# A change to a kernel

A Trainium2 kernel in raw Bass. Each change is traced through the code before it is run; then its result is given, and at the end why.

## The inputs

From the reference program:

~~~python
D_MODEL = 1024
BATCH = 1
SEQ = 256
DEPTH = 1
DEC_BATCH = 8
DEC_SEQ = 1
PAST_LEN = 2048
PAGE_SIZE = 128
D_MIX = D_MODEL
HEAD_DIM = 64
D_ATTN = D_MIX // 2
N_HEADS = D_ATTN // HEAD_DIM
N_KV = 2
Q_PER_KV = N_HEADS // N_KV
D_KV = N_KV * HEAD_DIM
WINDOW = 128
BLOCK = WINDOW
D_SSM = D_MIX - D_ATTN
SSM_H = 16
SSM_G = D_SSM // SSM_H
SSM_P = 64
D_IN = D_ATTN + 2 * D_KV + D_SSM
DT_MIN = 0.001
DT_MAX = 0.1
N_EXPERTS = 32
TOP_K = 4
D_FF = D_MODEL
SWIGLU_LIMIT = 7.0
SWIGLU_ALPHA = 1.702
PLE_DIM = 256
EPS = 1e-5
kernel_name = 'hymba_s5_swa_sink_moe_ple_step'
~~~

The reference program's inputs, by name, type and shape:

~~~text
x_prompt: float32 [1, 256, 1024]
x_sample: float32 [8, 1, 1024]
cache_k_win: float32 [1, 8, 128, 2, 64]
cache_v_win: float32 [1, 8, 128, 2, 64]
state_ssm_re: float32 [1, 8, 32, 64]
state_ssm_im: float32 [1, 8, 32, 64]
p_prompt: float32 [1, 1, 256, 256]
p_sample: float32 [1, 8, 1, 256]
norm_mix: float32 [1, 1024]
w_in: float32 [1, 1024, 1280]
sinks: float32 [1, 8]
ssm_lam_re: float32 [1, 32, 64]
ssm_lam_im: float32 [1, 32, 64]
ssm_log_step: float32 [1, 32]
ssm_b_re: float32 [1, 32, 64, 16]
ssm_b_im: float32 [1, 32, 64, 16]
ssm_c_re: float32 [1, 32, 16, 64]
ssm_c_im: float32 [1, 32, 16, 64]
ssm_d: float32 [1, 32, 16]
w_glu: float32 [1, 512, 512]
b_glu: float32 [1, 512]
norm_attn_out: float32 [1, 512]
norm_ssm_out: float32 [1, 512]
w_out: float32 [1, 1024, 1024]
norm_ffn: float32 [1, 1024]
w_router: float32 [1, 1024, 32]
b_router: float32 [1, 32]
w_up: float32 [1, 32, 1024, 2048]
b_up: float32 [1, 32, 2048]
w_down: float32 [1, 32, 1024, 1024]
b_down: float32 [1, 32, 1024]
norm_ple: float32 [1, 1024]
w_ple_gate: float32 [1, 1024, 1024]
w_ple_proj: float32 [1, 256, 1024]
norm_final: float32 [1024]
~~~

## The kernel

This version passes the check below. Parts that the changes do not touch are left out, as marked.

~~~python
from contextlib import ExitStack
import numpy as np
import concourse.bass as bass
from concourse import mybir
F32 = mybir.dt.float32
I32 = mybir.dt.int32
U32 = mybir.dt.uint32
ALU = mybir.AluOpType
ACT = mybir.ActivationFunctionType
AX = mybir.AxisListType
P = 128
D = 1024
SEQ, NB = 256, 8
T = SEQ + NB
KD = D // P
HEADS, KV, HD = 8, 2, 64
# ... lines 17 to 23 left out
NE, TOPK, FF = 32, 4, 1024
# ... lines 25 to 29 left out
VISITS = T * TOPK // (C + 1)
CHUNKS = [(0, P), (P, P), (SEQ, NB)]
SLOPES = [2.0 ** (-8.0 * (h + 1.0) / HEADS) for h in range(HEADS)]
SCALE = HD ** -0.5
FAR = 1e30
K_ID, K_TRI, K_ONE = 0, P, 2 * P
K_DIST = 3 * P
K_SBIAS = K_DIST + 2 * P
K_PAR = K_SBIAS + WIN + 1
K_HALF = K_PAR + 2
K_SAME = K_HALF + 2
K_OWN = K_SAME + 64
K_IOTA = K_OWN + NB
K_NTH = K_IOTA + C
K_OF = K_NTH + NE
# ... lines 45 to 56 stand in the diff
    k = np.zeros((P, K_N), np.float32)
    i = np.arange(P)
    k[:, K_ID:K_ID + P] = np.eye(P)
    k[:, K_TRI:K_TRI + P] = i[:, None] < i[None]
    k[:, K_ONE:K_ONE + P] = 1.0
    dist = i[:, None] + WIN - np.arange(2 * P)[None]
    k[:, K_DIST:K_DIST + 2 * P] = np.where((dist >= 0) & (dist <= WIN), dist, FAR)
    r = np.arange(64)
    slope = np.asarray(SLOPES)[r % HEADS]
    k[:64, K_SBIAS:K_SBIAS + WIN + 1] = -slope[:, None] / SCALE * (WIN - np.arange(WIN + 1))[None]
    k[:, K_PAR] = (i // H) % 2 == 0
# ... lines 68 to 78 left out
def hybrid_layer(nc, A, O):
    ctx = ExitStack()
    with ctx:
# ... lines 82 to 85 left out
        ps = ctx.enter_context(nc.psum_tensor("ps", [P, 8, 512], F32))
# ... lines 87 to 89 left out
        w_in = up_flat[:, 0:KD * D_IN].rearrange("p (k n) -> p k n", k=KD)
# ... lines 91 to 101 left out
        ident = kst[:, K_ID:K_ID + P]
# ... lines 103 to 107 left out
        fa = sb("fa", [P, KD, T])
        fb = sb("fb", [P, KD, T])
        vecs = sb("vecs", [P, V_N])
        final_g = sb("final_g", [P, D])
        router = sb("router", [P, KD, NE])
# ... lines 113 to 124 left out
        R_N = 12100
        region = sb("region", [P, R_N])
        used = [0]
        def part(n):
            used[0] += n
            assert used[0] <= R_N, used[0]
            return region[:, used[0] - n:used[0]]
        proj = part(10 * T).rearrange("p (k t) -> p k t", k=10)
# ... lines 133 to 137 left out
        pt = part(16 * P).rearrange("p (k n) -> p k n", k=16)
# ... lines 139 to 148 left out
        rows = fb[:].rearrange("p a b -> p (a b)")[:, 0:16 * P]
        pt_flat = pt.rearrange("p k n -> p (k n)")
# ... lines 151 to 155 left out
        sc = n_flat[:, 0:2048].rearrange("p (h n) -> p h n", h=HEADS)
# ... lines 157 to 173 left out
        top_i = sb("top_i", [P, 3, 8], U32)
        pick = sb("pick", [P, 2, TOPK, NE])
        used[0] = 0
        b_up = part(2 * FF)
        one_hot = part(C)
        sel = part(3 * 2 * C).rearrange("p (c a s) -> p c a s", c=3, a=2)
        sel_g = part(3 * 2 * C).rearrange("p (c a s) -> p c a s", c=3, a=2)
        xe = part(KD * 2 * C).rearrange("p (k s) -> p k s", k=KD)
        g_lim = part(512)
        w_pp = region[:, used[0] - 512:used[0] - 512 + 2 * D].rearrange("p (k n) -> p k n", k=2)
        u_lim = part(512)
# ... lines 185 to 190 stand in the diff
        p_tok = part(3 * PLE).rearrange("p (c n) -> p c n", c=3)
        p_t = part(2 * T).rearrange("p (k t) -> p k t", k=2)
        logits = part(3 * NE).rearrange("p (c n) -> p c n", c=3)
        mask = part(3 * NE).rearrange("p (c n) -> p c n", c=3)
        sg_t = part(2 * T).rearrange("p (a t) -> p a t", a=2)
        sq = proj[:, 6:8]
        def bank(b, n=512, parts=P, first=0):
            return ps[first:first + parts, b, 0:n]
        def col(t, n):
            return t.unsqueeze(2).to_broadcast([t.shape[0], t.shape[1], n])
        (ld_x, ld_win, ld_wglu, ld_wout, ld_vec, ld_par, ld_b, ld_c, ld_x0, ld_sink, ld_cache,
         ld_router, ld_bup, ld_gate_w, ld_p) = (sem(n) for n in (
            "ld_x", "ld_win", "ld_wglu", "ld_wout", "ld_vec", "ld_par", "ld_b", "ld_c", "ld_x0",
            "ld_sink", "ld_cache", "ld_router", "ld_bup", "ld_gate_w", "ld_p"))
        up_in = [sem(f"up_in{k}") for k in range(UP)]
        dn_in = [sem(f"dn_in{k}") for k in range(DN)]
        dve_step, act_step, pool_step, dve_loop = (sem(n) for n in ("dve_step", "act_step", "pool_step", "dve_loop"))
        names = ("n_ready st_k q_ps glu_ps s5_free up_free mix_ps dn_free f_out st_y c_ready par_sb b_ready "
                 "rot_ready trig last_in region_free hot_rdy hid_ps vec_ps norm_scaled norm_ps par_rows par_ps "
# ... lines 210 to 216 stand in the diff
                 "sig_rdy vis_flag vis_pos vis_hot vis_ps v_rank").split()
        Z = {n: sem(n) for n in names}
        def complex_product(tt, chain, out, a, b, scratch):
            tt(scratch[0], a[1], b[1], ALU.mult)
            tt(out[0], a[0], b[0], ALU.mult)
            tt(scratch[1], a[1], b[0], ALU.mult)
            chain(tt(out[1], a[0], b[1], ALU.mult))
            tt(out[0], out[0], scratch[0], ALU.subtract)
            chain(tt(out[1], out[1], scratch[1], ALU.add))
        def power_square(eng, chain, base, n_, scratch):
            out = [rows[:, 8 * P + 32 * n_ + 16 * r:8 * P + 32 * n_ + 16 * r + 16] for r in range(2)]
# ... lines 228 to 257 left out
        def _(sp):
# ... lines 259 to 271 left out
            for k in range(0, KD, 2):
# ... lines 273 to 279 left out
            sp.dma_start(router[:], A["w_router"][0].rearrange("(k p) n -> p k n", p=P)).then_inc(ld_router, 16)
# ... lines 281 to 294 left out
            def embedding_loads():
# ... lines 296 to 300 left out
                sp.dma_start(w_pp, A["w_ple_proj"][0].rearrange("(k p) n -> p k n", p=P)).then_inc(ld_p, 16)
            up_w = A["w_up"][0].rearrange("e (k p) n -> e k p n", p=P)
            dn_w = A["w_down"][0].rearrange("e (s k p) n -> e s p k n", p=P, k=2)
            def expert(e, t, first=False):
# ... lines 305 to 313 left out
                for s in range(DN):
                    if first:
                        sp.wait_ge(Z["mix_ps"], KD)
# ... lines 317 to 335 left out
        def _(pool):
            n = [0]
            def chain(ins):
                n[0] += 1
                ins.then_inc(pool_step, 1)
                pool.wait_ge(pool_step, n[0])
# ... lines 342 to 380 left out
            def hot(e, t, first=False):
                if not first:
                    pool.wait_ge(Z["hid_ps"], t)
                nc.gpsimd.tensor_copy(one_hot, ident[:, bass.ds(e, 1)].to_broadcast([P, C])).then_inc(Z["hot_rdy"], 1)
# ... lines 385 to 389 left out
        def _(pe):
            mm, tr = nc.tensor.matmul, nc.tensor.transpose
            pe.wait_ge(ld_x, 64)
            pe.wait_ge(ld_vec, 16 * 7)
            tr(bank(7, V_N), rows[0:V_N, 0:P], ident[0:V_N, 0:V_N]).then_inc(Z["vec_ps"], 1)
            n = 0
            for c, (t0, nt) in enumerate(CHUNKS):
                pe.wait_ge(Z["norm_scaled"], c + 1)
                for half in range(2):
                    for k in range(4):
                        m = tr(ps[:, 2 * c + half, k * nt:(k + 1) * nt],
                               n_tok[0:nt, c, (4 * half + k) * P:(4 * half + k + 1) * P], ident[0:nt, 0:nt])
                    m.then_inc(Z["norm_ps"], 1)
            pe.wait_ge(Z["par_rows"], 1)
            for j in range(7):
                m = tr(ps[:, 6, j * ST:(j + 1) * ST], rows[0:ST, (2 + j) * P:(3 + j) * P], ident[0:ST, 0:ST])
            m.then_inc(Z["par_ps"], 1)
            def project(slot, b, lhs):
                for k in range(KD):
                    m = mm(bank(b, T), lhs(k), fa[:, k, :], start=(k == 0), stop=(k == KD - 1))
# ... lines 410 to 419 left out
            for r in range(2):
                for k in range(4):
                    m = tr(ps[:, 4 + r, k * P:(k + 1) * P], c_bd[:, r, k], ident)
# ... lines 423 to 425 left out
            for r in range(2):
                m = tr(ps[:, 6, r * P:(r + 1) * P], rows[:, (10 + r) * P:(11 + r) * P], ident)
# ... lines 428 to 431 left out
            for r in range(2):
                for k in range(4):
                    m = tr(ps[:, 4 + r, k * P:(k + 1) * P],
                           b_bd[:, r, 4 * k:4 * k + 4].rearrange("p a m -> p (a m)"), ident)
# ... lines 436 to 438 left out
            def drive(i):
# ... lines 440 to 445 left out
                for r in range(2):
                    m = mm(ps[:, i % 2, SEQ * r:SEQ * r + SEQ], b_t[r][rows_, c, :], proj[rows_, 6 + c, 0:SEQ],
                           start=True, stop=True)
                m.then_inc(Z["bu_ps"], 1)
            def drive_samples():
                pe.wait_ge(Z["us_sb"], 1)
                for r in range(2):
                    for c in range(4):
                        m = mm(ps[:, 7, (4 * r + c) * 32:(4 * r + c + 1) * 32], b_t[r][:, c, :],
                               u_spread[:, c].rearrange("p j b -> p (j b)"), start=True, stop=True)
                m.then_inc(Z["bus_ps"], 1)
            def read_out_samples():
                pe.wait_ge(Z["state_s"], 1)
                for i in range(ST):
                    c, j = divmod(i, 4)
                    for n_ in range(2):
                        m = mm(ps[32 * j:32 * j + 32, 7, NB * c:NB * c + NB], c_t[n_][:, c, 32 * j:32 * j + 32],
                               xs_new[:, n_, i, :], start=(n_ == 0), stop=(n_ == 1))
                m.then_inc(Z["ys_ps"], 1)
            def read_out(i):
# ... lines 466 to 472 left out
                for n_, (w, v) in enumerate(((0, rot_c[:, a, 0]), (1, rot_c[:, a, 1]), (2, rot_s[:, a, 1]),
                                            (1, rot_s[:, a, 0]))):
                    m = mm(out, c_t[w][:, c, cols], v, start=(n_ == 0), stop=(n_ == 3))
                m.then_inc(Z["y_rot"], 1)
            def project_q(c, b):
                for k in range(KD):
                    for n_ in range(KV):
                        h = 4 * n_ + c
                        m = mm(ps[64 * n_:64 * n_ + 64, b, 0:T], w_in[:, k, h * HD:(h + 1) * HD], fa[:, k, :],
                               start=(k == 0), stop=(k == KD - 1))
# ... lines 483 to 492 left out
            def kv_to_tokens():
                pe.wait_ge(Z["q_sb"], 6)
                pe.wait_ge(Z["ypre"], 1)
                for j, (slot, c) in enumerate(((5, 0), (5, 1), (4, 1))):
                    tr(ps[:, 7, j * P:(j + 1) * P], proj[:, slot, c * P:(c + 1) * P], ident)
                for j, slot in enumerate((4, 5)):
                    m = tr(ps[0:NB, 6, j * P:(j + 1) * P], proj[:, slot, SEQ:T], ident)
                m.then_inc(Z["tok_ps"], 1)
            def scores(b):
                K = P * (b + 1)
                def head(c, n_, bank_, at):
                    r = slice(64 * n_, 64 * n_ + 64)
                    return mm(ps[:, bank_, at * K:(at + 1) * K], proj[r, c, b * P:(b + 1) * P], proj[r, 4, 0:K],
# ... lines 506 to 514 left out
                        for n_ in range(KV):
                            m = head(c, n_, 5 + n_, c)
                    m.then_inc(Z["score_ps"], 1)
                    for n_ in range(KV):
                        if n_ == 0:
                            pe.wait_ge(Z["att_sb"], 1)
                        else:
                            pe.wait_ge(Z["score_read"], 2)
                        for c in (2, 3):
                            m = head(c, n_, (7, 5)[n_], c - 2)
                        m.then_inc(Z["score_ps"], 1)
            p_fills = [0]
# ... lines 527 to 545 stand in the diff
                               kv_tok[:, kc_, (h // 4) * HD:(h // 4 + 1) * HD], start=(kc_ == 0), stop=(kc_ == nk - 1))
                m.then_inc(Z["o_ps"], 1)
            def att_transposes(b):
                pe.wait_ge(Z["att_scaled"], b + 1)
                if b == 0:
                    pe.wait_ge(Z["score_read"], 4)
                for k in range(4):
                    m = tr(ps[:, 6, k * P:(k + 1) * P], att[:, b, k * P:(k + 1) * P], ident)
                m.then_inc(Z["att_ps"], 1)
            def cache_transposes():
                pe.wait_ge(ld_cache, 32)
                pe.wait_ge(Z["p_sb"], p_fills[0])
                for f, b_ in enumerate((5, 7)):
                    for q in range(4):
                        m = tr(ps[:, b_, q * P:(q + 1) * P], kc[:, 4 * f + q], ident)
                    m.then_inc(Z["kct_ps"], 1)
            def sample_scores():
                pe.wait_ge(Z["kct_sb"], 3)
                pe.wait_ge(Z["q_spread"], 1)
                for b_ in range(NB):
                    m = mm(ps[0:64, 5, 0:WIN + 1], spread[:, b_ * 64:(b_ + 1) * 64], kc_t[:, b_, :],
                           start=(b_ == 0), stop=(b_ == NB - 1))
                m.then_inc(Z["ssc_ps"], 1)
            def turn_sample_probs():
                pe.wait_ge(Z["s_expd"], 1)
                pe.wait_ge(Z["s_oready"], 1)
                tr(ps[:, 7, 0:64], s_sc[:, 0:WIN], ident[0:64, 0:64])
                tr(ps[0:NB, 7, 64:128], s_own[:], ident[0:64, 0:64]).then_inc(Z["s_pps"], 1)
            def sample_values():
                pe.wait_ge(Z["s_pspread"], 2)
                for b_ in range(NB):
                    mm(ps[0:64, 5, 0:P], spread[:, b_ * 64:(b_ + 1) * 64], vc[:, b_, :], start=(b_ == 0), stop=False)
                mm(ps[0:64, 5, 0:P], s_ownT[:], kv_new[:, 1, :], start=False, stop=True).then_inc(Z["s_ops"], 1)
            def sample_norm():
                pe.wait_ge(Z["s_ossq"], 1)
                mm(ps[0:64, 7, 0:1], kst[0:64, K_SAME:K_SAME + 64], s_small[0:64, 5:6], start=True, stop=True
                   ).then_inc(Z["s_gps"], 1)
            def turn_sample_outputs():
                pe.wait_ge(Z["s_onorm"], 1)
                tr(ps[:, 6, 0:64], s_o[:].rearrange("p a d -> p (a d)"), ident[0:64, 0:64]).then_inc(Z["s_otps"], 1)
            drive(0)
            project_u(3)
            for i in range(ST + 1):
# ... lines 589 to 598 left out
                if i == AT_KVTOK:
                    kv_to_tokens()
                for b in range(2):
                    if i == AT_SCORES[b]:
                        scores(b)
                    if i == AT_VALUES[b]:
                        p_transposes(b)
                        values(b)
                    if i == AT_TURN[b]:
# ... lines 608 to 620 left out
            for c in range(KM):
                for k in range(KM):
                    m = mm(bank(c, T), w_glu[:, k, c * P:(c + 1) * P], y_t[:, k, :], start=(k == 0), stop=(k == KM - 1))
# ... lines 624 to 626 left out
            for r in range(2):
                tr(ps[:, 7, r * P:(r + 1) * P], xs_flat[:, r * P:(r + 1) * P], ident)
            for r in range(2):
                m = tr(ps[0:ST, 7, (2 + r) * P:(3 + r) * P], last[:, r], ident)
            m.then_inc(Z["state_ps"], 1)
            pe.wait_ge(Z["s_ot"], 1)
            for c in range(KM):
                pe.wait_ge(Z["ssm_sq"], c + 1)
                m = mm(bank(6, T), ones, sq[:, c % 2], start=(c == 0), stop=(c == KM - 1))
                m.then_inc(Z["ssm_ssq"], 1)
            pe.wait_ge(ld_wout, 16)
            pe.wait_ge(Z["att_t"], 2)
            def mixed_back(half):
                pe.wait_ge(Z["mix_sb"], 4 * (half + 1))
                for c, (t0, nt) in enumerate(CHUNKS):
                    n_ = 3 * half + c
                    if n_ >= 2:
                        pe.wait_ge(Z["back_add"], n_ - 1)
                    for k in range(4):
                        m = tr(ps[0:nt, 4 + n_ % 2, k * P:(k + 1) * P], fa[:, 4 * half + k, t0:t0 + nt], ident)
                    m.then_inc(Z["back_ps"], 1)
            for o in range(KD):
                if o >= 4:
                    pe.wait_ge(Z["mix_sb"], o - 3)
                for k in range(KD):
                    if o == 0 and k == 4:
                        pe.wait_ge(Z["ssm_n"], KM)
                    m = mm(bank(o % 4, T), w_out[:, k, o * P:(o + 1) * P], fb[:, k, :], start=(k == 0), stop=(k == KD - 1))
                m.then_inc(Z["mix_ps"], 1)
                if o == 5:
                    mixed_back(0)
            mixed_back(1)
            for c, (t0, nt) in enumerate(CHUNKS):
                pe.wait_ge(Z["norm_scaled"], 3 + c + 1)
                for half in range(2):
                    b_ = (0, 1, 2, 3, 6, 7)[2 * c + half]
                    for k in range(4):
                        m = tr(ps[:, b_, k * nt:(k + 1) * nt],
                               n_tok[0:nt, c, (4 * half + k) * P:(4 * half + k + 1) * P], ident[0:nt, 0:nt])
# ... lines 666 to 688 stand in the diff
                    mm(ps[:, 5, c * NE:(c + 1) * NE], ones, mask[:, k, :], start=(k == 0), stop=False)
                mm(ps[:, 5, c * NE:(c + 1) * NE], tri[0:nt, :], mask[0:nt, c, :], start=(c == 0), stop=True)
            for c, (t0, nt) in enumerate(CHUNKS):
                m = mm(ps[:, 5, 3 * NE:4 * NE], ones[0:nt, :], mask[0:nt, c, :], start=(c == 0), stop=(c == 2))
            m.then_inc(Z["cnt_ps"], 1)
# ... lines 694 to 699 stand in the diff
                for c, (t0, nt) in enumerate(CHUNKS):
                    for half in range(2):
                        if c < 2:
                            m = mm(ps[:, SHARE_B[c][half], :], weights[rows_, t0:t0 + P], outputs(half),
                                   start=True, stop=True)
                        else:
                            m = mm(ps[64 * half:64 * half + 64, SHARE_B[c][half], :], weights[rows_, t0:t0 + 64], outputs(half),
# ... lines 707 to 713 stand in the diff
                mm(ps[:, 5, 0:1], tri, v_flag, start=True, stop=True).then_inc(Z["vis_pos"], 1)
                pe.wait_ge(Z["vis_hot"], 1)
                mm(ps[:, 5, 0:VISITS], ones, v_from, start=True, stop=True)
                mm(ps[0:1, 5, 64:64 + VISITS], kst[:, K_OF + 1:K_OF + 2], v_hot, start=True, stop=True)
                mm(ps[0:1, 5, 64 + VISITS:65 + VISITS], ones[:, 0:1], v_flag, start=True, stop=True
                   ).then_inc(Z["vis_ps"], 1)
                pe.wait_ge(Z["n_ready"], 1)
            def gather(p):
                if isinstance(p, int) and p == 0:
                    pe.wait_ge(Z["pp_sb"], 5)
                pe.wait_ge(Z["sel_rdy"], p + 1)
                for k in range(KD):
                    for c, (t0, nt) in enumerate(CHUNKS):
                        m = mm(ps[:, X_B[k // 4], (k % 4) * P:(k % 4 + 1) * P], n_tok[0:nt, c, k * P:(k + 1) * P],
# ... lines 728 to 730 left out
            def up(t, slots):
                for k in range(UP + 1):
# ... lines 733 to 736 left out
                    for q in range(4):
                        w = (ring_up[:, k] if k < UP else b_up)[:, q * 512:(q + 1) * 512]
                        m = mm(ps[64 * (q % 2):64 * (q % 2) + 64, q // 2, :], xe[:, k, slots] if k < UP else one_hot, w,
                               start=(k == 0), stop=(k == UP))
                    m.then_inc(Z["up_free"] if k < UP else Z["hid_ps"], 1)
            def turn_activations(t):
                pe.wait_ge(Z["act_rdy"], t + 1)
                for j in range(4):
                    m = tr(ps[:, T_B, j * P:(j + 1) * P], act_v[:, j * P:(j + 1) * P], ident)
                m.then_inc(Z["at_ps"], 1)
            def down(t):
                pe.wait_ge(Z["at_sb"], t + 1)
                for f in range(FF // P):
                    if f % 2 == 0:
                        pe.wait_ge(dn_in[f // 2], 16 * t + 16)
                    for half in range(2):
                        m = mm(ps[64 * half:64 * half + 64, O_B, :], act_t[:, f % 4, 64 * (f // 4):64 * (f // 4) + 64],
# ... lines 754 to 756 left out
            def turn_selection(n_):
                pe.wait_ge(Z["selg_rdy"], n_ + 1)
                for c, (t0, nt) in enumerate(CHUNKS):
                    m = tr(ps[:, T_B, t0:t0 + nt], sel_g[0:nt, c].rearrange("p a s -> p (a s)"), ident[0:nt, 0:nt])
# ... lines 761 to 765 left out
            def pair(p, place=None):
                t = 2 * p
                pe.wait_ge(Z["xe_rdy"], 2 * p + 2)
                if place == "first":
                    pe.wait_ge(ld_bup, 16)
                    pe.wait_ge(Z["pp_sb"], KD)
# ... lines 772 to 795 left out
            def gather_visit(v):
                pe.wait_ge(Z["sel_rdy"], PAIRS + 1 + v)
                for k in range(KD):
                    for c, (t0, nt) in enumerate(CHUNKS):
                        m = mm(ps[:, 2, k * C:(k + 1) * C], n_tok[0:nt, c, k * P:(k + 1) * P], sel[0:nt, c, 0],
# ... lines 801 to 825 left out
            for c, (t0, nt) in enumerate(CHUNKS):
                pe.wait_ge(Z["norm_scaled"], 6 + c + 1)
                for half in range(2):
                    b_ = (0, 1, 6, 7, 2, 5)[2 * c + half]
                    for k in range(4):
                        m = tr(ps[:, b_, k * nt:(k + 1) * nt],
                               n_tok[0:nt, c, (4 * half + k) * P:(4 * half + k + 1) * P], ident[0:nt, 0:nt])
# ... lines 833 to 835 left out
            def back(half):
                pe.wait_ge(Z["gz_mul"], 4 * (half + 1))
                for c, (t0, nt) in enumerate(CHUNKS):
                    n_ = 3 * half + c
                    if n_ >= 2:
                        pe.wait_ge(Z["back_add"], 6 + n_ - 1)
                    for k in range(4):
                        m = tr(ps[0:nt, 4 + n_ % 2, k * P:(k + 1) * P], fa[:, 4 * half + k, t0:t0 + nt], ident)
                    m.then_inc(Z["back_ps"], 1)
            for o in range(KD):
# ... lines 846 to 848 left out
                for k in range(KD):
                    m = mm(bank(b_, T), w_gate[:, k, o * P:(o + 1) * P], fb[:, k, :], start=(k == 0), stop=(k == KD - 1))
# ... lines 851 to 855 left out
        def _(act):
            f = nc.scalar.activation
            n = [0]
            def chain(ins):
                n[0] += 1
                ins.then_inc(act_step, 1)
                act.wait_ge(act_step, n[0])
# ... lines 863 to 874 left out
            def roots(n_):
                for c, (t0, nt) in enumerate(CHUNKS):
# ... lines 877 to 884 left out
            for c, (t0, nt) in enumerate(CHUNKS):
# ... lines 886 to 893 left out
            f(vecs[:], bank(7, V_N), ACT.Copy).then_inc(Z["vec_sb"], 1)
            act.wait_ge(Z["par_ps"], 1)
            f(pcols, ps[:, 6, 0:7 * ST].rearrange("p (a b) -> p a b", a=7), ACT.Copy).then_inc(Z["par_sb"], 1)
            def u_copies(pieces):
                for j in pieces:
                    act.wait_ge(Z["u_ps"], j + 1)
                    f(proj[:, 6 + j, :], bank(U_BANK[j], T), ACT.Copy).then_inc(Z["u_sb"], 1)
            u_copies((0, 1))
            act.wait_ge(Z["c_ps"], 1)
            f(c_t[0], ps[:, 4].rearrange("p (k n) -> p k n", k=4), ACT.Copy)
            f(c_t[1], ps[:, 5].rearrange("p (k n) -> p k n", k=4), ACT.Copy)
            f(c_t[2], ps[:, 4].rearrange("p (k n) -> p k n", k=4), ACT.Copy, scale=-1.0).then_inc(Z["c_sb"], 1)
            act.wait_ge(Z["x0_ps"], 1)
            f(x0_t, ps[:, 6, 0:2 * P].rearrange("p (r n) -> p r n", r=2), ACT.Copy).then_inc(Z["x0_sb"], 1)
            u_copies((2,))
            act.wait_ge(Z["b_ps"], 1)
            f(b_t[0], ps[:, 4].rearrange("p (k n) -> p k n", k=4), ACT.Copy)
            f(b_t[1], ps[:, 5].rearrange("p (k n) -> p k n", k=4), ACT.Copy).then_inc(Z["b_sb"], 1)
            u_copies((3,))
            def qkv():
                for n_, slot in enumerate((4, 5, 0, 1, 2, 3)):
                    act.wait_ge(Z["q_ps"], n_ + 1)
                    m = f(proj[:, slot, :], bank(5 + n_ % 2, T), ACT.Copy)
                    m.then_inc(Z["q_sb"], 1)
            def kv_tokens():
                act.wait_ge(Z["tok_ps"], 1)
                chain(f(kv_tok[:], ps[:, 7, 0:3 * P].rearrange("p (a n) -> p a n", a=3), ACT.Copy))
                chain(f(kv_new[:], ps[0:NB, 6, 0:2 * P].rearrange("p (a n) -> p a n", a=2), ACT.Copy))
                nc.scalar.nop().then_inc(Z["tok_sb"], 1)
            def exps(b):
                K = P * (b + 1)
                act.wait_ge(Z["m_neg"], b + 1)
                for h in range(HEADS):
                    f(sc[:, h, 0:K], sc[:, h, 0:K], ACT.Exp, bias=mneg[:, h:h + 1], scale=SCALE,
                      accum_out=rsum[:, h:h + 1])
                f(esink, esink, ACT.Exp).then_inc(Z["expd"], 1)
            fills = [0]
            def p_copies(b):
# ... lines 932 to 938 stand in the diff
                f(pt_flat[:, 0:D_ATTN], att[:, b], ACT.Square,
                  accum_out=small[:, 80 + b:81 + b]).then_inc(Z["att_ssq"], 1)
                act.wait_ge(Z["att_ssq"], b + 1)
                f(small[:, 84 + b:85 + b], small[:, 80 + b:81 + b], ACT.Sqrt, scale=1.0 / D_ATTN, bias=eps
                  ).then_inc(Z["att_root"], 1)
            def cache_copies():
                for q, b_ in enumerate((5, 7)):
                    act.wait_ge(Z["kct_ps"], q + 1)
                    f(kc_t[:, 4 * q:4 * q + 4, 0:WIN], ps[:, b_].rearrange("p (k n) -> p k n", k=4), ACT.Copy
                      ).then_inc(Z["kct_sb"], 1)
                f(kc_t[:, :, WIN:WIN + 1], proj[:, 4, SEQ:T].unsqueeze(2), ACT.Copy).then_inc(Z["kct_sb"], 1)
# ... lines 950 to 966 left out
            for c in range(KM):
# ... lines 968 to 970 left out
                f(kc_t.rearrange("p b n -> p (b n)")[:, (c % 2) * T:(c % 2 + 1) * T], bank(c, T), ACT.Sigmoid,
                  bias=vecs[:, V_GLU + c:V_GLU + c + 1]).then_inc(Z["glu_sig"], 1)
            act.wait_ge(Z["state_ps"], 1)
            f(x0_t, ps[:, 7, 0:2 * P].rearrange("p (r n) -> p r n", r=2), ACT.Copy)
            chain(f(mini[0:ST, :].rearrange("p (r n) -> p r n", r=2),
                    ps[0:ST, 7, 2 * P:4 * P].rearrange("p (r n) -> p r n", r=2), ACT.Copy))
            for c in range(KM):
                act.wait_ge(Z["ssm_y"], c + 1)
                if c >= 2:
                    act.wait_ge(Z["ssm_ssq"], c - 1)
                f(sq[:, c % 2], fb[:, 4 + c, :], ACT.Square).then_inc(Z["ssm_sq"], 1)
            act.wait_ge(Z["ssm_ssq"], KM)
            f(sq[:, 1], bank(6, T), ACT.Sqrt, scale=1.0 / D_SSM, bias=eps).then_inc(Z["ssm_root"], 1)
            for r in range(2):
                act.dma_start(O[8 + r][0].rearrange("b (k g) p -> (b k) (g p)", g=2), x0_t[:, r]).then_inc(Z["st_k"], 16)
                act.dma_start(O[4 + r][0, 0].rearrange("(k g) p -> k (g p)", g=2), mini[0:ST, r * P:(r + 1) * P]
                              ).then_inc(Z["st_k"], 16)
            for o in range(KD):
                act.wait_ge(Z["mix_ps"], o + 1)
                f(fa[:, o, :], bank(o % 4, T), ACT.Copy).then_inc(Z["mix_sb"], 1)
            for c, (t0, nt) in enumerate(CHUNKS):
# ... lines 992 to 997 stand in the diff
            for c, (t0, nt) in enumerate(CHUNKS):
                f(top[0:nt, c, 16:20], top[0:nt, c, 0:4], ACT.Exp, bias=top[0:nt, c, 12:13],
                  accum_out=top[0:nt, c, 20:21]).then_inc(Z["w_exp"], 1)
            for o in range(KD):
# ... lines 1002 to 1008 stand in the diff
                act.wait_ge(Z["g_rdy"], t + 1)
                f(sig, g_lim, ACT.Sigmoid, scale=ALPHA).then_inc(Z["sig_rdy"], 1)
                act.wait_ge(Z["at_ps"], t + 1)
                f(act_t, ps[:, 3].rearrange("p (j n) -> p j n", j=4), ACT.Copy).then_inc(Z["at_sb"], 1)
            def selection(n_):
                act.wait_ge(Z["gt_ps"], n_ + 1)
                f(g_t[:, 0:T], ps[:, 3, 0:T], ACT.Copy).then_inc(Z["gt_sb"], 1)
            def outputs(t, a):
                act.wait_ge(Z["dn_free"], DN * t + DN)
                for half in range(2):
                    m = f(out_e[C * a:C * a + C, half], ps[64 * half:64 * half + 64, 4], ACT.Copy)
# ... lines 1020 to 1031 left out
            for c, (t0, nt) in enumerate(CHUNKS):
# ... lines 1033 to 1035 left out
            for o in range(KD):
# ... lines 1037 to 1039 left out
                f(sg_t[:, o % 2], bank(o % 4, T), ACT.Sigmoid).then_inc(Z["gz_sig"], 1)
            for c, (t0, nt) in enumerate(CHUNKS):
                act.wait_ge(Z["back_add"], 6 + 4 + c)
# ... lines 1043 to 1046 left out
        def _(dve):
            V = nc.vector
            n = [0]
            def chain(ins):
                n[0] += 1
                ins.then_inc(dve_step, 1)
                dve.wait_ge(dve_step, n[0])
            def norm_rows(n_):
                for c, (t0, nt) in enumerate(CHUNKS):
# ... lines 1056 to 1096 left out
            for c, (t0, nt) in enumerate(CHUNKS):
                for half in range(2):
                    dve.wait_ge(Z["norm_ps"], 0 + 2 * c + half + 1)
                    V.tensor_tensor(fa[:, 4 * half:4 * half + 4, t0:t0 + nt],
# ... lines 1101 to 1122 left out
            def spread_sample_u():
                chain(V.memset(u_spread, 0.0))
                dve.wait_ge(Z["u_sb"], 4)
                for j in range(4):
                    r = slice(32 * j, 32 * j + 32)
                    m = V.tensor_copy(u_spread[r, :, j], proj[r, 6:10, SEQ:T])
                m.then_inc(Z["us_sb"], 1)
            def scan(i):
                a = i % 2
                cs = cos_t[:, a].unsqueeze(1).to_broadcast([P, 2, SEQ])
# ... lines 1133 to 1137 left out
                V.tensor_tensor(prod_p, bu, cs, ALU.mult)
# ... lines 1139 to 1149 left out
                V.tensor_tensor(rot_c[:, a], z, cs, ALU.mult)
                V.tensor_tensor(rot_s[:, a], z, sn, ALU.mult).then_inc(Z["rot_ready"], 1)
            def biases(b):
# ... lines 1153 to 1156 left out
                for n_, heads in enumerate(steps):
                    dve.wait_ge(Z["score_ps"], b + n_ + 1)
                    for h, bank_, at in heads:
                        m = V.scalar_tensor_tensor(sc[:, h, 0:K], kst[:, K_DIST + 2 * P - K:K_DIST + 2 * P],
# ... lines 1161 to 1166 left out
                chain(V.tensor_reduce(mx, sc[:, :, 0:K], AX.X, ALU.max))
# ... lines 1168 to 1183 left out
            def att_turned(b):
                dve.wait_ge(Z["att_ps"], b + 1)
                V.tensor_tensor(fb[:, 0:4, b * P:(b + 1) * P], ps[:, 6].rearrange("p (k n) -> p k n", k=4),
                                col(vecs[:, V_OUT:V_OUT + 4], P), ALU.mult).then_inc(Z["att_t"], 1)
            sp72 = spread.rearrange("p (b s) -> p b s", s=72)
            def spread_queries():
                dve.wait_ge(Z["q_sb"], 6)
                chain(V.memset(spread, 0.0))
                for c in range(4):
                    for n_ in range(KV):
                        r = slice(64 * n_, 64 * n_ + 64)
                        m = V.tensor_copy(sp72[r, :, 4 * n_ + c:4 * n_ + c + 1], proj[r, c, SEQ:T].unsqueeze(2))
# ... lines 1196 to 1228 left out
            def sample_turned():
                dve.wait_ge(Z["s_otps"], 1)
                for par in range(2):
                    r = slice(64 * par, 64 * par + 64)
                    m = V.tensor_tensor(fb[r, 0:4, SEQ:T],
                                        ps[r, 6, 0:64].rearrange("p (b c a) -> p a c b", b=NB, a=2)[:, par],
                                        col(vecs[r, V_OUT:V_OUT + 4], NB), ALU.mult)
                m.then_inc(Z["s_ot"], 1)
# ... lines 1237 to 1251 left out
            def sample_y():
                dve.wait_ge(Z["ys_ps"], 1)
                for c in range(KM):
                    m = V.scalar_tensor_tensor(proj[:, 6 + c, SEQ:T], proj[:, 6 + c, SEQ:T],
# ... lines 1256 to 1258 left out
            for i in range(ST + 1):
# ... lines 1260 to 1267 left out
                if i == AT_SPREAD:
                    spread_queries()
                for b in range(2):
                    if i == AT_BIAS[b]:
                        biases(b)
                    if i == AT_ATTENDED[b]:
                        attended(b)
                    if i == AT_SCALE[b]:
                        att_scale(b)
                    if i == AT_TURNED[b]:
# ... lines 1278 to 1295 left out
            for c in range(KM):
                dve.wait_ge(Z["glu_sig"], c + 1)
                V.tensor_tensor(fb[:, 4 + c, :], y_t[:, c, :],
                                kc_t.rearrange("p b n -> p (b n)")[:, (c % 2) * T:(c % 2 + 1) * T], ALU.mult
# ... lines 1300 to 1303 left out
            for c in range(KM):
                V.scalar_tensor_tensor(fb[:, 4 + c, :], fb[:, 4 + c, :], vecs[:, V_OUT + 4 + c:V_OUT + 5 + c], sq[:, 0],
                                       ALU.mult, ALU.mult).then_inc(Z["ssm_n"], 1)
            n_ = 0
            for half in range(2):
                for c, (t0, nt) in enumerate(CHUNKS):
                    n_ += 1
                    dve.wait_ge(Z["back_ps"], n_)
                    xh = x_tok[0:nt, c, 512 * half:512 * half + 512]
                    V.tensor_tensor(xh, xh, ps[0:nt, 4 + (n_ - 1) % 2, :], ALU.add).then_inc(Z["back_add"], 1)
            norm_rows(1)
            for c, (t0, nt) in enumerate(CHUNKS):
                for half in range(2):
                    dve.wait_ge(Z["norm_ps"], 6 + 2 * c + half + 1)
                    b_ = (0, 1, 2, 3, 6, 7)[2 * c + half]
                    V.tensor_tensor(fb[:, 4 * half:4 * half + 4, t0:t0 + nt],
                                    ps[:, b_, 0:4 * nt].rearrange("p (k n) -> p k n", k=4),
                                    col(vecs[:, V_FFN + 4 * half:V_FFN + 4 * half + 4], nt), ALU.mult
                                    ).then_inc(Z["norm_sb"], 1)
            V.memset(mask, 0.0)
            V.memset(gate[:], 0.0)
            chain(V.memset(rank[:], -1.0))
            chain(V.memset(sel_g, 0.0))
# ... lines 1327 to 1338 stand in the diff
                chain(m)
                V.tensor_scalar(top[r, cs, 12:13], top[r, cs, 0:1], -1.0, None, ALU.mult)
                for c in range(cs.start, cs.stop):
                    m = V.max_index(top_i[r, c], top[r, c, 0:8], logits[r, c])
                chain(m)
                chain(V.tensor_copy(top[r, cs, 24:32], top_i[r, cs]))
            V.engine_nop().then_inc(Z["topv"], 1)
            for cs, nt in groups:
                r, nc_ = slice(0, nt), cs.stop - cs.start
                shape = [nt, nc_, TOPK, NE]
                iota = kst[r, K_IOTA:K_IOTA + NE].unsqueeze(1).unsqueeze(1).to_broadcast(shape)
                by_expert = pick[r, 0:nc_].rearrange("p c k e -> p c e k")
                chain(V.tensor_tensor(pick[r, 0:nc_], iota, top[r, cs, 24:28].unsqueeze(3).to_broadcast(shape), ALU.is_equal))
                chain(V.tensor_reduce(mask[r, cs], by_expert, AX.X, ALU.add))
                dve.wait_ge(Z["w_exp"], cs.stop)
                chain(V.reciprocal(top[r, cs, 21:22], top[r, cs, 20:21]))
                chain(V.tensor_tensor(top[r, cs, 16:20], top[r, cs, 16:20],
                                      top[r, cs, 21:22].to_broadcast([nt, nc_, TOPK]), ALU.mult))
                chain(V.tensor_tensor(pick[r, 0:nc_], pick[r, 0:nc_], top[r, cs, 16:20].unsqueeze(3).to_broadcast(shape),
                                      ALU.mult))
                chain(V.tensor_reduce(gate[r, cs, 0:NE], by_expert, AX.X, ALU.add))
            V.engine_nop().then_inc(Z["mask_sb"], 1)
            dve.wait_ge(Z["cnt_ps"], 1)
# ... lines 1362 to 1388 left out
            def added(n_):
                if not (isinstance(n_, int) and n_ == 0):
                    dve.wait_ge(Z["cmb_read"], 4 * n_)
                for c, (t0, nt) in enumerate(CHUNKS):
# ... lines 1393 to 1400 left out
            def activation(t):
                dve.wait_ge(Z["hid_ps"], t + 1)
                V.tensor_scalar(g_lim, bank(0), LIMIT, None, ALU.min).then_inc(Z["g_rdy"], 1)
                V.tensor_scalar(u_lim, bank(1), -LIMIT, LIMIT, ALU.max, ALU.min).then_inc(dve_loop, 1)
# ... lines 1405 to 1441 left out
            def gathered_visit(v):
                dve.wait_ge(Z["xg_ps"], 2 * PAIRS + 1 + v)
                V.tensor_tensor(xe[:, :, 0:C], ps[:, 2].rearrange("p (k s) -> p k s", k=KD),
                                col(vecs[:, V_FFN:V_FFN + KD], C), ALU.mult).then_inc(Z["xe_rdy"], 1)
# ... lines 1446 to 1465 left out
            for c, (t0, nt) in enumerate(CHUNKS):
                for half in range(2):
                    dve.wait_ge(Z["norm_ps"], 12 + 2 * c + half + 1)
                    b_ = (0, 1, 6, 7, 2, 5)[2 * c + half]
                    V.tensor_tensor(fb[:, 4 * half:4 * half + 4, t0:t0 + nt],
# ... lines 1471 to 1473 left out
            def residual(half):
                for c, (t0, nt) in enumerate(CHUNKS):
                    n_ = 3 * half + c
                    dve.wait_ge(Z["back_ps"], 6 + n_ + 1)
                    xh = x_tok[0:nt, c, 512 * half:512 * half + 512]
                    V.tensor_tensor(xh, xh, ps[0:nt, 4 + n_ % 2, :], ALU.add).then_inc(Z["back_add"], 1)
            dve.wait_ge(Z["pp_sb"], KD)
            for o in range(KD):
# ... lines 1482 to 1488 left out
            for c, (t0, nt) in enumerate(CHUNKS):
# ... lines 1490 to 1512 left out
~~~

## The check

Each version is built for the chip and then run in the instruction-level simulator with its race detector on. The run must end, and the outputs must be finite and agree with the reference within bounds. A version can fail by a data race, a semaphore race, a deadlock, NaN or inf, wrong values, a read of memory that it has not written, or a refusal by the build. The simulator fills memory that was never written with NaN and refuses most reads of bytes that still belong to an earlier tile. The race detector takes semaphore waits and drains, with what follows from them, as order. Queue order serves between TensorE's matmuls and transposes, except in the row-tile case below; on another engine it does not order a compute instruction's write after an earlier compute instruction's read, whatever the distance. It also counts as data races, when nothing orders them, two engines on one PSUM bank and 32-partition quadrant, reads included; two matmuls from different row tiles of one tiling mode into one bank and quadrant; and two Pool instructions in which different Q7 cores both read or both write the same 16 partitions, the cores being counted from each operand's start partition. A wait on an engine's compute instruction covers its earlier compute instructions. Most reads of SBUF or PSUM bytes last written under another tensor's name are refused, padding included.

## Change 1, to the kernel above

~~~diff
--- before.py
+++ after.py
@@ -45,12 +45,13 @@
 K_EPS = K_OF + 2
 K_N = K_OF + 4
 V_MIX, V_FFN, V_PLE, V_OUT, V_D, V_GLU, V_N = 0, 8, 16, 24, 32, 36, 40
-AT_KVTOK, AT_SCORES, AT_VALUES, AT_TURN = 6, (6, 9), (8, 11), (10, 13)
+AT_KVTOK, AT_SCORES, AT_VALUES, AT_TURN = 6, (6, 9), (8, 11), (11, 14)
 AT_S_SCORES, AT_S_TURN, AT_S_VALUES, AT_S_NORM = 12, 14, 15, 16
-AT_SPREAD, AT_BIAS, AT_ATTENDED, AT_SCALE, AT_TURNED = 7, (7, 9), (8, 12), (9, 12), (10, 13)
+AT_SPREAD, AT_BIAS, AT_ATTENDED, AT_SCALE, AT_TURNED = 7, (7, 9), (9, 12), (10, 13), (11, 14)
 AT_S_BIAS, AT_S_OWN, AT_S_OUT = 13, 14, 15
 U_BANK = (0, 1, 2, 7)
 PP_BANK = (6, 7, 0, 1, 2, 6, 7, 0)
+P_BANK = ((5, 6), (5, 7))
 V_BANK = (7, 6)
 UP, DN = 8, 4
 def shape_constants():
@@ -185,6 +186,7 @@
         sig = part(512)
         act_v = part(512)
         act_t = part(512).rearrange("p (j n) -> p j n", j=4)
+        logits_t = region[0:NE, used[0]:used[0] + T]
         out_e = part(D).rearrange("p (h n) -> p h n", h=2)
         g_t = part(3 * P)
         gates_t = part(T + C)
@@ -210,7 +212,7 @@
                  "norm_sb u_ps c_ps x0_ps c_sb b_ps b_sb u_sb bu_read bu_ps y_read y_rot q_sb tok_ps tok_sb "
                  "att_sb att_t score_read score_ps expd p_sb p_ps o_ps att_scaled att_ps kct_ps kct_sb q_spread "
                  "ssc_ps s_expd s_oready s_pps s_pspread s_ops s_ossq s_gps s_onorm s_otps state_s ys_ps gelu "
-                 "state_ps ssm_sq ssm_ssq s_ot mix_sb ssm_n back_add back_ps lg_ps mask_sb cnt_ps gtr_ps gtr_sb "
+                 "state_ps ssm_sq ssm_ssq s_ot mix_sb ssm_n back_add back_ps lg_ps mask_sb cnt_ps gtr_ps by_expert_sb "
                  "sel_rdy xg_ps dn_sb gt_sb cmb_read cmb_ps xe_rdy act_rdy at_ps selg_rdy gt_ps at_sb "
                  "hi_ready bus_ps us_sb pT_ps pT_sb pp_sb pp_ps gz_mul gz_sig gz_ps par_exp par_red norm_ssq norm_root par_sin vec_sb "
                  "x0_sb m_neg att_ssq att_root s_mneg s_groot ypre ssm_y glu_sig ssm_root topv w_exp g_rdy "
@@ -527,19 +529,19 @@
             def p_transposes(b):
                 nk = b + 1
                 pe.wait_ge(Z["expd"], b + 1)
-                if b == 1:
-                    pe.wait_ge(Z["att_t"], 1)
                 for f in range(2 * nk):
-                    if f >= 3:
-                        pe.wait_ge(Z["p_sb"], p_fills[0] - 2)
+                    if f >= 2:
+                        pe.wait_ge(Z["p_sb"], p_fills[0] - 1)
                     for q in range(4):
                         h, kc_ = divmod(4 * f + q, nk)
-                        m = tr(ps[:, 5 + f % 3, q * P:(q + 1) * P], sc[:, h, kc_ * P:(kc_ + 1) * P], ident)
+                        m = tr(ps[:, P_BANK[b][f % 2], q * P:(q + 1) * P], sc[:, h, kc_ * P:(kc_ + 1) * P], ident)
                     m.then_inc(Z["p_ps"], 1)
                     p_fills[0] += 1
             def values(b):
                 nk = b + 1
                 pe.wait_ge(Z["p_sb"], p_fills[0])
+                if b == 1:
+                    pe.wait_ge(Z["att_t"], 1)
                 for h in range(HEADS):
                     for kc_ in range(nk):
                         m = mm(ps[:, V_BANK[b], h * HD:(h + 1) * HD], pt[:, h * nk + kc_, :],
@@ -666,23 +668,28 @@
                     m.then_inc(Z["norm_ps"], 1)
             pe.wait_ge(Z["norm_sb"], 12)
             pe.wait_ge(ld_router, 64)
-            for c, (t0, nt) in enumerate(CHUNKS):
-                for k in range(KD):
-                    m = mm(ps[0:nt, 4, c * NE:(c + 1) * NE], fb[:, k, t0:t0 + nt], router[:, k, :],
-                           start=(k == 0), stop=(k == KD - 1))
+            for k in range(KD):
+                m = mm(ps[0:NE, 4, 0:T], router[:, k, :], fb[:, k, :], start=(k == 0), stop=(k == KD - 1))
             m.then_inc(Z["lg_ps"], 1)
             pe.wait_ge(ld_p, 48)
             for k in range(2):
                 for c, (t0, nt) in enumerate(CHUNKS):
                     m = tr(ps[:, 6 + k, t0:t0 + nt], p_tok[0:nt, c, k * P:(k + 1) * P], ident[0:nt, 0:nt])
             m.then_inc(Z["pT_ps"], 1)
+            pe.wait_ge(Z["by_expert_sb"], 1)
+            for c, (t0, nt) in enumerate(CHUNKS):
+                m = tr(ps[0:nt, 5, c * NE:(c + 1) * NE], logits_t[:, t0:t0 + nt], ident[0:NE, 0:NE])
+            m.then_inc(Z["lg_ps"], 1)
             pe.wait_ge(Z["pT_sb"], 1)
-            for o in range(KD):
-                if o >= 5:
-                    pe.wait_ge(Z["pp_sb"], o - 4)
-                for k in range(2):
-                    m = mm(bank(PP_BANK[o], T), w_pp[:, k, o * P:(o + 1) * P], p_t[:, k, :], start=(k == 0), stop=(k == 1))
-                m.then_inc(Z["pp_ps"], 1)
+            def embedding(pieces):
+                for o in pieces:
+                    if o >= 5:
+                        pe.wait_ge(Z["pp_sb"], o - 4)
+                    for k in range(2):
+                        m = mm(bank(PP_BANK[o], T), w_pp[:, k, o * P:(o + 1) * P], p_t[:, k, :],
+                               start=(k == 0), stop=(k == 1))
+                    m.then_inc(Z["pp_ps"], 1)
+            embedding(range(6))
             pe.wait_ge(Z["mask_sb"], 1)
             for c, (t0, nt) in enumerate(CHUNKS):
                 for k in range(c):
@@ -694,6 +701,7 @@
             for c, (t0, nt) in enumerate(CHUNKS):
                 m = tr(ps[0:NE, 3, t0:t0 + nt], gate[0:nt, c, 0:NE], ident[0:nt, 0:nt])
             m.then_inc(Z["gtr_ps"], 1)
+            embedding(range(6, KD))
             G_B, U_B, T_B, O_B, X_B = 0, 1, 3, 4, (2, 5)
             SHARE_B = ((6, 7), (G_B, U_B), (2, 2))
             def shares(weights, outputs, rows_=slice(0, P)):
@@ -707,7 +715,7 @@
                                    start=True, stop=True)
                     m.then_inc(Z["cmb_ps"], 1)
             def output_biases():
-                pe.wait_ge(Z["gtr_sb"], 1)
+                pe.wait_ge(Z["by_expert_sb"], 2)
                 shares(gates_t, lambda half: b_down[:, half * 512:(half + 1) * 512])
             def visit_list():
                 pe.wait_ge(Z["vis_flag"], 1)
@@ -932,7 +940,7 @@
                 for q in range(2 * (b + 1)):
                     fills[0] += 1
                     act.wait_ge(Z["p_ps"], fills[0])
-                    f(pt[:, 4 * q:4 * q + 4], ps[:, 5 + q % 3].rearrange("p (k n) -> p k n", k=4), ACT.Copy
+                    f(pt[:, 4 * q:4 * q + 4], ps[:, P_BANK[b][q % 2]].rearrange("p (k n) -> p k n", k=4), ACT.Copy
                       ).then_inc(Z["p_sb"], 1)
             def att_root(b):
                 act.wait_ge(Z["att_sb"], b + 1)
@@ -992,6 +1000,8 @@
                 act.wait_ge(Z["back_add"], 4 + c)
                 f(n_tok[0:nt, c], x_tok[0:nt, c], ACT.Square, accum_out=stat[0:nt, c, 0:1]).then_inc(Z["norm_ssq"], 1)
             roots(1)
+            act.wait_ge(Z["lg_ps"], 1)
+            f(logits_t, ps[0:NE, 4, 0:T], ACT.Copy).then_inc(Z["by_expert_sb"], 1)
             act.wait_ge(Z["pT_ps"], 1)
             f(p_t, ps[:, 6:8, 0:T], ACT.Copy).then_inc(Z["pT_sb"], 1)
             act.wait_ge(Z["topv"], 1)
@@ -1002,7 +1012,7 @@
                 act.wait_ge(Z["pp_ps"], o + 1)
                 f(fa[:, o, :], bank(PP_BANK[o], T), ACT.Copy).then_inc(Z["pp_sb"], 1)
             act.wait_ge(Z["gtr_ps"], 1)
-            f(gates_t[0:NE, 0:T], ps[0:NE, 3, 0:T], ACT.Copy).then_inc(Z["gtr_sb"], 1)
+            f(gates_t[0:NE, 0:T], ps[0:NE, 3, 0:T], ACT.Copy).then_inc(Z["by_expert_sb"], 1)
             act.wait_ge(Z["hot_rdy"], 1)
             act.dma_start(b_up[0:NE, :], A["b_up"][0]).then_inc(ld_bup, 16)
             def activation(t):
@@ -1327,12 +1337,12 @@
             chain(V.memset(g_t, 0.0))
             chain(V.memset(gates_t, 0.0))
             V.engine_nop().then_inc(Z["region_free"], 1)
-            dve.wait_ge(Z["lg_ps"], 1)
+            dve.wait_ge(Z["lg_ps"], 2)
             dve.wait_ge(ld_router, 64)
             groups = ((slice(0, 2), P), (slice(2, 3), NB))
             for cs, nt in groups:
                 r, nc_ = slice(0, nt), cs.stop - cs.start
-                chain(V.tensor_tensor(logits[r, cs], ps[r, 4, cs.start * NE:cs.stop * NE].rearrange("p (c n) -> p c n", n=NE),
+                chain(V.tensor_tensor(logits[r, cs], ps[r, 5, cs.start * NE:cs.stop * NE].rearrange("p (c n) -> p c n", n=NE),
                                       router_b[r].unsqueeze(1).to_broadcast([nt, nc_, NE]), ALU.add))
                 for c in range(cs.start, cs.stop):
                     m = V.max(top[r, c, 0:8], logits[r, c])
~~~

### Trace

1. The diff, in order.
 - Constants: AT_TURN (10,13)→(11,14), AT_ATTENDED[0] 8→9, AT_SCALE (9,12)→(10,13), AT_TURNED (10,13)→(11,14). New P_BANK.
 - `logits_t`: a view of `region` on 32 partitions, 264 columns, at the start of `out_e`.
 - Semaphore `gtr_sb` becomes `by_expert_sb`.
 - `p_transposes`: banks 5/6 or 5/7, wait at f >= 2; the `att_t` wait moves into `values`.
 - Router product into bank 4 as [32,264], then copied by ACT, then transposed into bank 5. `lg_ps` counts 2.
 - Embedding split into 0..5 and 6..7.
 - `output_biases` waits for `by_expert_sb` 2.
 - ACT: `p_copies` banks, the logits copy, the gate copy's increment.
 - DVE waits for `lg_ps` 2 and reads bank 5.

2. Attention order on PE. i=8: `p_transposes(0)`, `values(0)`. i=9: `scores(1)`, whose third batch waits for `att_sb` 1. Is that a cycle now that `attended(0)` sits at DVE i=9? In DVE's b loop, b=0 comes first, so `attended(0)` precedes `biases(1)` at i=9. By its name it needs the `o_ps` that PE gave at i=8; its body is left out. `biases(1)` can then have its score banks. It closes on loop order.

3. PE i=11: b=0 gives `att_transposes(0)`, then b=1 gives `p_transposes(1)` and `values(1)`. The first waits for `att_scaled` 1, which belongs to `att_scale(0)` at DVE i=10. `values(1)` waits for `att_t` 1, from `att_turned(0)` at DVE i=11, which needs only `att_ps` 1 issued just before. No printed wait points back. The bodies of `attended` and `att_scale` and ACT's calls of `exps`, `p_copies` and `att_root` are left out. If ACT placed `p_copies(1)` ahead of `att_root(0)` there would be a cycle, but no printed line shows that.

4. Probability banks. b=0, f=0,1: banks 5,6, no wait, fill count ends at 2. b=1: f=0 bank 5 (count 2), f=1 bank 7 (count 3), f=2 bank 5 waits for `p_sb` 4-1=3, f=3 bank 7 waits for 5-1=4. `p_sb` 3 is the copy of b=1 f=0 and 4 that of f=1. ACT reads `P_BANK[b][q % 2]` for q=0..3: 5,7,5,7, the same sequence. The count is exact.

5. May f=0,1 of b=1 start without `att_t`? Bank 6 holds `att_transposes(0)`, and these fills no longer touch bank 6. Banks 5 and 7 held the scores of block 1. The wait for `expd` 2 follows `m_neg` 2, which ACT waits for before `exps(1)` and which by name follows the DVE maximum over all scores. Bank 7's earlier `values(0)` was released by `att_sb` 1. `values(1)` writes bank 6 only after `att_t` 1, hence after DVE read bank 6. That closes it.

6. `att_root` uses `pt_flat[:, 0:512]` as scratch. It waits for `att_sb` b+1, which follows the value products, so PE has finished reading `pt`. For b=0, a later `p_copies(1)` overwrites it on ACT; `act.wait_ge(Z["att_ssq"], b + 1)` closes the scratch write.

7. Later stages. `att_transposes(1)` at i=14 writes bank 6 after `att_scaled` 2 (DVE i=13), and `attended(1)` is at DVE i=12. `cache_transposes` writes banks 5 and 7 after `p_sb` 6; it does not touch bank 6. `turn_sample_outputs` writes bank 6 after `s_onorm`; DVE's AT_S_OUT is 15, while `att_turned(1)` is at 14, so a wait on the later DVE work covers the earlier read. The exact calls are left out.

8. Place of `logits_t`. With C=64: b_up 2048, one_hot 2112, sel 2496, sel_g 2880, xe 3904, g_lim 4416, u_lim 4928, sig 5440, act_v 5952, act_t 6464. So `logits_t` is 6464..6728. `w_pp` is 3904..5952, `g_t` starts at 7488, `gates_t` at 7872, `p_tok` at 8200, so neither DVE's memsets nor the two loads overlap it. The name is still `region`. All 32×264 elements are written by ACT before PE reads them. No space is added.

9. Is ACT's write ordered after the attention-phase users of those columns? ACT waits for `lg_ps` 1; that product waits for `norm_sb` 12, which covers earlier DVE work, and PE's own earlier work completes in order. Earlier ACT reads are covered through `mix_sb`, which PE waited for. Which old view lies at 6464 is left out; a state DMA from `x0_t` or `mini` would need `st_k`, and their addresses are not printed. Later `out_e` writes wait for `dn_free`, from PE matmuls after the transposes. No printed conflict.

10. Router product: stationary `router[:, k, :]` is [128,32], moving `fb[:, k, :]` is [128,264], output 32×264 fp32 = 1056 bytes in one bank. Bank 4 was last read by DVE's `back_add`, before `norm_sb`. The chain starts at k=0 and stops at 7. Legal: the Trainium skill's PSUM page allows a group of at most one 2 KiB bank.

11. Transposes: input [32, nt], identity 32×32, output [nt,32] at columns 0, 32, 64 of bank 5. All three use row tile 0, so they are not different row tiles. Bank 5's old reader, `back_add`, is covered by `norm_sb`. DVE reads columns 0..63 on 128 partitions and 64..95 on 8: all written. The count matmuls reuse bank 5 after `mask_sb`, which follows those reads.

12. Semaphores. `lg_ps`: 1 at the product, 2 after PE's wait for `by_expert_sb` 1, which ACT gives after its wait for 1. DVE waits for 2. `by_expert_sb` reaches 2 only after `gtr_ps`, which PE gives after passing its wait for 1. `output_biases` wants 2, the gate copy. Could a hidden line still name `gtr_sb`? Not visible; its printed increment and wait are both renamed.

13. Is there a cycle at routing? DVE increments `region_free` before waiting for `lg_ps` 2, and the loads behind `ld_p` wait for neither. ACT: logits copy, `pT_sb`, then `topv`. PE gives `lg_ps` 2 before embedding, so DVE reaches `topv` and ACT its exps. Embedding o=5 waits for `pp_sb` 1, reachable after `w_exp`; `mask_sb` needs `w_exp` too. ACT's o=6 waits for `pp_ps` 7, issued after `gtr_ps`. That copy waits for nothing later on PE. Closed.

14. Embedding 6 and 7: banks 7 and 0, waits `pp_sb` 2 and 3, whose owners are o=1 (bank 7) and o=2 (bank 0). The count and gate outputs use banks 5 and 3. These products now follow `cnt_ps`, so could DVE overwrite `w_pp` or `p_t` meanwhile? The printed writer of `g_lim` waits for `hid_ps`, later on PE. DVE lines 1362 to 1388 are left out. `gather(0)` still wants `pp_sb` 5, for bank 2, and bank 7 or 0 is reused by `output_biases` only after `by_expert_sb` 2, which follows all eight copies.

15. Weighing: no printed line yields a fault. The riskiest access is ACT's write of `logits_t` over old region bytes, closed as far as printed by `act.wait_ge(Z["lg_ps"], 1)` behind `norm_sb` 12. What remains is the unseen ACT placement of step 3 and the unseen owner of columns 6464..6728. The forecast is a pass.

Verdict before the run: it passes the check (chance of passing: 76 in 100).

### Result

The version passed the check.

## Why change 1 passed

A near version deadlocked:

~~~text
DeadlockException: Deadlock detected!
simulate(): machine quiescent with 68 timeline(s) still parked — deadlock:
  core 0 I-103: parked on SemWait { wait: SyncWait { sync_type: semaphore, id: 166, ant_name: Some("y_rot"), wait_mode: sem_ge_imm, wait_value: Some(16), wait_reg: None }, receive_overhead_ns: 0 }
  core 0 I-1195: parked on SemWait { wait: SyncWait { sync_type: semaphore, id: 172, ant_name: Some("score_read"), wait_mode: sem_ge_imm, wait_value: Some(2), wait_reg: None }, receive_overhead_ns: 29 }
[cut]
~~~

From that version to this one (the hunks that bear on the fault; 12 others are left out):

~~~diff
--- before.py
+++ after.py
@@ -46,10 +46,11 @@
 K_N = K_OF + 4
 V_MIX, V_FFN, V_PLE, V_OUT, V_D, V_GLU, V_N = 0, 8, 16, 24, 32, 36, 40
-AT_KVTOK, AT_SCORES, AT_VALUES, AT_TURN = 6, (6, 9), (8, 11), (10, 14)
+AT_KVTOK, AT_SCORES, AT_VALUES, AT_TURN = 6, (6, 9), (8, 11), (11, 14)
 AT_S_SCORES, AT_S_TURN, AT_S_VALUES, AT_S_NORM = 12, 14, 15, 16
-AT_SPREAD, AT_BIAS, AT_ATTENDED, AT_SCALE, AT_TURNED = 7, (7, 10), (9, 13), (10, 13), (10, 14)
+AT_SPREAD, AT_BIAS, AT_ATTENDED, AT_SCALE, AT_TURNED = 7, (7, 9), (9, 12), (10, 13), (11, 14)
 AT_S_BIAS, AT_S_OWN, AT_S_OUT = 13, 14, 15
 U_BANK = (0, 1, 2, 7)
 PP_BANK = (6, 7, 0, 1, 2, 6, 7, 0)
+P_BANK = ((5, 6), (5, 7))
 V_BANK = (7, 6)
 UP, DN = 8, 4
~~~

The easiest break is the order of block 1's scores against block 0's turn. On PE, `scores(1)` at i=9 holds `pe.wait_ge(Z["score_read"], 2)`. By its name that is DVE's read of the scores in `biases(1)`; the increment is left out. `att_transposes(0)` comes later on PE and holds `score_read` 4 besides `att_scaled` 1. `att_turned(0)` on DVE starts with `dve.wait_ge(Z["att_ps"], b + 1)`.

So DVE must reach `biases(1)` before `att_turned(0)`. Here `AT_BIAS` is (7, 9) and `AT_TURNED` (11, 14): at i=9 DVE runs `attended(0)`, giving `att_sb` 1, then `biases(1)`; the turn waits until i=11 on both engines.

The near version had `AT_BIAS` (7, 10) and `AT_TURNED` (10, 14). DVE's loop `for b in range(2)` then puts `att_turned(0)` before `biases(1)` at i=10. It waits for `att_ps` 1, which PE issues at its i=10, behind `scores(1)`, which waits for `biases(1)`: a cycle. The message fits: I-1195 waits for `score_read` 2, and the only printed wait for that value is PE's in `scores(1)`; I-103 waits for `y_rot` 16 and is likely downstream. The rule, from the code: each engine's program is in order, so a wait blocks what follows it.

On a chip. No chip run of this version is shown, and a pass in the simulator leaves that open.

The trace in hindsight. The forecast was right. Steps 2 and 3 took up the deciding order, but only partly.

Step 2: "whose third batch waits for `att_sb` 1". In the printed branch the second batch (bank 7) has that wait; the third (bank 5) waits for `score_read` 2, the near run's parked wait, which the trace never names.

Step 3: "The first waits for `att_scaled` 1" leaves out `pe.wait_ge(Z["score_read"], 4)`, which applies for b == 0. So its "No printed wait points back" was untested there; `biases(1)` at i=9 closes it.

Steps 2, 3, 7, 9 and 14 rested on left-out bodies. The pass settles the doubts on ACT's placement and on columns 6464..6728 in the simulator. Step 15 ranked `logits_t` as riskiest; the near run shows the schedule was.

To carry over. When a change moves slots in per-engine schedules such as `AT_BIAS` and `AT_TURNED`, list every wait in each moved stage and check, including the order of `b` within one `i`, that no stage waits on another engine's stage queued behind its own later one.
